# A change to a kernel

A Trainium2 kernel in Tile. Each change is traced through the code before it is run; then its result is given, and at the end why.

## The inputs

From the reference program:

~~~python
D_MODEL = 1024
BATCH = 1
SEQ = 256
DEPTH = 2
GRID_W = 64
CTX_LEN = 256
N_MIXERS = 2
N_HEADS = 16
HEAD_DIM = D_MODEL // N_HEADS
NA_KH = 8
NA_KW = 16
NA_QCB = NA_KW
NA_KCB = 2 * NA_KW
WA_KV_HEADS = 4
WA_GROUPS = N_HEADS // WA_KV_HEADS
WA_WINDOW = 128
WA_BLOCK = 128
D_FF = 2816
FFN_RES = 0.5
ROPE_BASE = 10000.0
N_MOD = 9
ALPHA = (2 * DEPTH) ** 0.25
BETA = (8 * DEPTH) ** -0.25
LN_EPS = 1e-5
NEG_INF = -1e30
N_NA_LAYERS = (DEPTH + 1) // 2
N_WA_LAYERS = DEPTH // 2
SGU_HEADS = 4
SGU_HEAD_DIM = 64
SGU_W = SGU_HEADS * SGU_HEAD_DIM
CHUNK = 128
FNET_GROUPS = 4
FNET_GROUP_DIM = 64
FNET_W = FNET_GROUPS * FNET_GROUP_DIM
MLA_HEADS = 4
QK_NOPE_DIM = 128
QK_ROPE_DIM = 64
QK_DIM = QK_NOPE_DIM + QK_ROPE_DIM
V_DIM = 128
Q_LORA = 256
KV_LORA = 128
MLA_W = MLA_HEADS * V_DIM
Q_BLOCK = 128
ROPE_THETA = 10000.0
OFF_U = 0
OFF_V = OFF_U + SGU_W
OFF_F = OFF_V + SGU_W
OFF_Q = OFF_F + FNET_W
OFF_KV = OFF_Q + Q_LORA
OFF_KR = OFF_KV + KV_LORA
N_EXPERTS = 16
EPS = 1e-6
def setup_inputs(seed=0):
    out = dict(first_inputs(seed))
    for name, value in second_inputs(seed + 1).items():
        if name != "x":
            out[name + "_2"] = value
    return out
def setup_inputs(seed=0):
    import zlib
    import numpy as np
    out = dict(_drawn_inputs(seed))
    spreads = {}
    factors = {'ctx': 3.528,
     'b_mod': 7.356,
     'na_rpb': 8.0,
     'wa_sinks': 8.0,
     'ctx_2': 3.392,
     'b_ada_2': 4.233,
     'sgu_norm_2': 8.0,
     'b_sgu_2': 8.0,
     'q_lora_norm_2': 8.0,
     'kv_lora_norm_2': 8.0,
     'q_norm_2': 8.0,
     'k_norm_2': 8.0}
    for name, (base, spread) in spreads.items():
        noise = np.random.default_rng([zlib.crc32(name.encode()), seed]).standard_normal(out[name].shape)
        drawn = base * np.exp(spread * noise) if base else spread * noise
        out[name] = __import__('jax').numpy.asarray(drawn.astype(out[name].dtype))
    for name, factor in factors.items():
        out[name] = (out[name] * factor).astype(out[name].dtype)
    return out
~~~

## The kernel

This version passes the check below. Parts that the changes do not touch are left out, as marked.

~~~python
from contextlib import ExitStack
import numpy as np
import concourse.bacc as bacc
import concourse.bass as bass
import concourse.tile as tile
from concourse import mybir
from concourse.bass_utils import run_bass_kernel_spmd
F32 = mybir.dt.float32
F32R = mybir.dt.float32r
AF = mybir.ActivationFunctionType
ALU = mybir.AluOpType
AX = mybir.AxisListType.X
P = 128
D = 1024
KT = D // P
NT = 512
HALF = 256
FT = 22
FH = FT // 2
ALPHA = 4.0 ** 0.25
LN_EPS = 1e-5
RMS_EPS = 1e-6
NEG = -1e30
LOWEST = -3e38
QK_SCALE = 192.0 ** -0.5
BLK1 = [(0, l, c) for l in range(2) for c in range(9)]
BLK2 = [(1, l, c) for l in range(2) for c in range(6)]
CHUNKS = BLK1 + BLK2
CI = {c: i for i, c in enumerate(CHUNKS)}
PE_CHUNKS = [(0, 0, 0), (0, 0, 1)]
DV_CHUNKS = [c for c in CHUNKS if c not in PE_CHUNKS]
EARLY = 3
RING = 6, 7, 0, 1, 2, 3, 4, 5
FILLS = [(56, 72), (64, 32)]
def chunk_variants(ch):
    b, l, c = ch
    if l == 1 and ((b == 0 and c > 4) or (b == 1 and c > 1)):
        return (0,)
    return (0, 1)
def is_gate(ch):
    b, l, c = ch
    return c % 3 == 2
def constants():
# ... lines 44 to 52 left out
    out["ropeT"] = np.stack(
        [np.tile(cos64.T, (2, 1)), np.tile(sin64.T, (2, 1))], 1
# ... lines 55 to 80 left out
    out["iota"] = np.tile(np.arange(32, dtype=f), (P, 1))
# ... lines 82 to 89 left out
    def kmajor(w):
        k = w.shape[-2] // P
        w = w.reshape(*w.shape[:-2], k, P, w.shape[-1])
        return np.swapaxes(w, -3, -2)
    def halves(w):
        w = kmajor(w)
        w = w.reshape(*w.shape[:-1], 2, 512)
        return c(np.moveaxis(w, -2, -4))
# ... lines 98 to 177 left out
def build(nc, tc, a, out, es, probe=None, stop=None):
    V, S, G, T = nc.vector, nc.scalar, nc.gpsimd, nc.tensor
    uid = [0]
    def nm(s):
        uid[0] += 1
        return f"{s}_{uid[0]}"
    def pool(name, stack=es, space=None, side="left"):
        kw = {"space": space} if space else {"reuse_waits": "tile", "side": side}
        return stack.enter_context(tc.tile_pool(name=name, bufs=1, **kw))
    cst = pool("cst")
    per = pool("per")
    dn, fb = [None], [None]
    ps = pool("ps", space=bass.MemoryType.PSUM)
# ... lines 191 to 193 left out
    def set_banks(**kw):
        roles.clear()
        roles.update(kw)
    def bank(role):
        ids = roles[role]
        i = turn[role] = (turn.get(role, -1) + 1) % len(ids)
        return ps.tile([P, 512], F32, tag=f"p{ids[i]}", name=nm("p" + role))
    FFN_BANKS = dict(B=(0, 1, 2, 3), A=(4, 5, 6, 7), U0=(4, 5), U1=(6, 7), U2=(0, 1), G=(4, 5), U=(6, 7))
    ATT_BANKS = dict(
        L=(0, 1, 2, 3), B=(0, 1), R=(0, 1), T=(2, 3), A=(4, 5, 6, 7), S=(4, 5, 6), O=(7,),
        U0=(4, 5), U1=(6, 7),
    )
    MIX_BANKS = dict(U0=(4, 5, 6, 7), U1=(4, 5, 6, 7), A=(0, 1, 2, 3), B=(4, 5, 6, 7), H=(4, 5), T=(6, 7), S=(0, 1, 2, 3), O=(4, 5), R=(4, 5), L=(6, 7))
    EXP_BANKS = dict(
        A=(4, 5, 6, 7), B=(0, 1, 2, 3), R=(4, 5, 0, 1), X0=(2, 3), X1=(0, 1),
    )
    set_banks(**FFN_BANKS)
    def const(name, where=None):
        t = (where or cst).tile(list(a[name].shape), F32, name=nm(name))
        nc.sync.dma_start(t, a[name])
        return t
    def mm3(o, lh, ll, rh, rl, start, stop):
        T.matmul(o, lh, rh, start=start, stop=False)
        T.matmul(o, lh, rl, start=False, stop=False)
        T.matmul(o, ll, rh, start=False, stop=stop)
    last_dve = [None]
    ident = const("ident")
    x = [per.tile([P, D], F32, tag=f"x{t}", bufs=1, name=f"x{t}") for t in range(4)]
    mc = cst.tile([P, len(CHUNKS), 2, KT], F32, name="mc")
    def row():
        return dn[0].tile([P, D], F32, tag="raw", bufs=6, name=nm("raw"))
    def raw(src, shape):
        t = row()
        n = int(np.prod(shape))
        v = t[:, :n]
        if len(shape) == 2:
            v = v.rearrange("p (a b) -> p a b", b=shape[1])
        nc.sync.dma_start(v, src)
        return v
    def first_operand():
        new_u()
        uh, ul = uh_ul
        sc = cst.tile([P, 2, KT], F32, tag="affs", bufs=2, name=nm("affs"))
        tags = ["modw", "modw", "modw", "lnr0", "lnr1"]
        bufs = {"modw": 3, "lnr0": 1, "lnr1": 1}
        def modulation(j):
            b = bank("G")[:, :HALF]
            for hf in range(2):
                tag = tags[(2 * j + hf) % 5]
                w = fb[0].tile([P, 4, HALF], F32, tag=tag, bufs=bufs[tag], name=nm("wm"))
# ... lines 244 to 254 left out
            sb = dn[0].tile([P, 512], F32, tag="rt", bufs=2, name=nm("pes"))[:, :HALF]
# ... lines 256 to 265 left out
        def operand(j):
# ... lines 267 to 269 left out
            u32 = dn[0].tile([P, 2, HALF], F32, tag="u32", bufs=2, name=nm("u32"))
# ... lines 271 to 289 left out
    class Dense:
        def __init__(self, stack):
            weights, rest = pool(nm("dw"), stack), pool(nm("dn"), stack)
            self.of = dict.fromkeys(["raw"] + [f"w{i}" for i in range(4)], weights)
            self.rest = rest
        def tile(self, shape, dtype, tag, **kw):
            return self.of.get(tag, self.rest).tile(shape, dtype, tag=tag, **kw)
    def dense(stack):
        dn[0] = Dense(stack)
# ... lines 299 to 304 left out
    silc = fb[0].tile([P, KT, 32], F32, name="silc")
    V.memset(silc, 0.0)
    S.activation(silc[:, :, 0:2], ccol[:, :, 0:2], AF.Silu)
    halfneg = cst.tile([P, 8], F32, name="halfneg")
    last_dve[0] = V.memset(halfneg, -0.5)
    lncol = const("lncol", fb[0])
    zeros = fb[0].tile([P, HALF], F32, name="zeros")
    V.memset(zeros, 0.0)
    cb = {}
    def cond_rows(b):
        for v in range(2):
            t = fb[0].tile([P, D], F32, tag=f"cb{v}", name=nm("cb"))
            nc.scalar.dma_start(t, a["crow"][2 * b + v].partition_broadcast(P))
            S.activation(t, t, AF.Silu)
            cb[(b, v)] = t
    def filler():
        done_rows = set()
        for ch in DV_CHUNKS:
# ... lines 323 to 327 left out
            for j in range(KT):
                w = fb[0].tile([P, D], F32, tag="modw", bufs=3, name=nm("modw"))
                nc.sync.dma_start(w, src[:, j])
                with tc.issue_after(last_dve[0].ins):
                    for v in chunk_variants(ch):
                        junk = fb[0].tile([P, D], mybir.dt.bfloat16, tag="junk", name=nm("junk"))
# ... lines 334 to 347 left out
    def fill(n=1):
        for _ in range(n):
            ch = next(fill_it, None)
            if ch is None:
                if fill_at[0] is not None:
                    fill_done.add(fill_at[0])
                return False
            if fill_at[0] not in (None, ch):
                fill_done.add(fill_at[0])
            fill_at[0] = ch
        return True
    class Pace:
        def __init__(self, total, steps):
            self.total, self.steps, self.at, self.n = total, steps, 0, 0
        def __call__(self, w):
            self.at += w
            while self.n < self.total and self.n * self.steps < self.total * self.at:
                self.n += 1
                fill()
    def need(ch):
        if ch in PE_CHUNKS:
            return
        while ch not in fill_done:
            if not fill():
                break
    def mcol(ch, v, k):
        return mc[:, CI[ch], v, k : k + 1]
    def gate_scratch(ch, nv, role="B"):
        need(ch)
        n = nv * KT
        tb = bank(role)
        T.transpose(tb[:n, :P], mc[:, CI[ch], :nv].rearrange("p v k -> p (v k)"), ident)
        sb = per.tile([2 * KT, P], F32, tag="grs", bufs=1, name=nm("grs"))
        V.tensor_copy(sb[:n], tb[:n, :P])
        scr = dr.tile([nv, KT, P], F32, name=nm("gscr"))
        G.dma_start(scr.rearrange("v a b -> (v a) b"), sb[:n])
        return scr
    def gate_rows(ch, nv, scr=None):
        scr = gate_scratch(ch, nv) if scr is None else scr
        gates = {}
        for v in range(nv):
            gates[v] = per.tile([P, D], F32, tag=f"gate{v}", name=nm("gate"))
            row = scr[v : v + 1].rearrange("o a b -> o (a b)")
            G.dma_start(gates[v], row.to_broadcast([P, D]))
        return gates
    def split(src, on=V):
# ... lines 394 to 396 left out
        w = dn[0].tile([P, 2, 1024], F32R, tag=f"w{i}", bufs=1, name=nm("w"))
# ... lines 398 to 407 left out
    def new_u(n=NT):
        uh_ul[0] = dn[0].tile([P, KT, n], F32R, tag="uh", name=nm("uh"))
        uh_ul[1] = dn[0].tile([P, KT, n], F32R, tag="ul", name=nm("ul"))
    def to_u(src, v, sc, sh, uh, ul, role=None, c0=None):
        c0 = v * HALF if c0 is None else c0
        c1 = c0 + HALF
        for kk in range(KT // 2):
# ... lines 415 to 423 left out
            u32 = dn[0].tile([P, 2, HALF], F32, tag="u32", bufs=2, name=nm("u32"))
            for k2 in range(2):
# ... lines 426 to 428 left out
                )
            ks = slice(2 * kk, 2 * kk + 2)
            V.tensor_copy(uh[:, ks, c0:c1], u32)
            V.tensor_tensor(
                ul[:, ks, c0:c1], u32, uh[:, ks, c0:c1].bitcast(F32), ALU.subtract
            )
    def ffn_affine(b, l, c_sh, ln=None):
        sc = cst.tile([P, 2, KT], F32, tag="affs", bufs=2, name=nm("affs"))
        sh = cst.tile([P, 2, KT], F32, tag="affh", bufs=2, name=nm("affh"))
# ... lines 438 to 447 left out
    def project(units, lhs, toks, evac, tag="A", tail=1, each=None, between=None):
        units = list(units)
        banks = {}
        toks = list(toks)
        if tail == 4 and len(toks) == 2:
            tail = 2
        step = len(toks) // 2 if tail > 1 else 2
        pairs = [toks[i : i + step] for i in range(0, len(toks), step)]
        n_head = max(0, len(units) - tail)
        def run(i, w, ks, ts):
            wh, wl = w
            n = wh.shape[-1]
            for t in ts:
                if i == 0:
                    banks[t] = bank(tag)
                for kk, k in enumerate(ks):
                    lh, ll = lhs(k, t)
                    mm3(
                        banks[t][:, :n],
                        lh,
                        ll,
                        wh[:, kk],
                        wl[:, kk],
                        start=(i == 0 and kk == 0),
                        stop=(i == len(units) - 1 and kk == len(ks) - 1),
                    )
                if i == len(units) - 1:
                    evac(t, banks[t][:, :n])
        for i in range(n_head):
            w, ks = units[i]()
            run(i, w, ks, toks)
            if each:
                each()
        last = [units[i]() for i in range(n_head, len(units))]
        for j, ts in enumerate(pairs):
            if between:
                between(j)
            for i, (w, ks) in enumerate(last):
                run(n_head + i, w, ks, ts)
    def wunits(src, nk, per_split):
        n = int(src.shape[-1])
        def unit(s0, s1):
            return lambda: (split(raw(src[:, s0:s1], (s1 - s0, n))), range(s0, s1))
        return [unit(s0, min(nk, s0 + per_split)) for s0 in range(0, nk, per_split)]
    def residual(gates, coef, alpha, dh, add=G):
        def evac(t, y):
            sl = slice(dh * 512, dh * 512 + 512)
            tmp = dn[0].tile([P, 512], F32, tag="rt", bufs=2, name=nm("rt"))
            V.scalar_tensor_tensor(tmp, y, coef, gates[t // 2][:, sl], ALU.mult, ALU.mult)
            if alpha is None:
                add.tensor_tensor(x[t][:, sl], x[t][:, sl], tmp, ALU.add)
            else:
                V.scalar_tensor_tensor(
                    x[t][:, sl], x[t][:, sl], alpha, tmp, ALU.mult, ALU.add
                )
        return evac
    def ln_tile(t, st):
        mv = per.tile([P, 2], F32, tag="mv", bufs=4, name=nm("mv"))
        V.bn_aggr(mv, st)
        V.tensor_scalar(mv[:, 1:2], mv[:, 1:2], LN_EPS, None, ALU.add)
        root = G.tensor_tensor(mv[:, 1:2], mv[:, 1:2], halfneg[:, 0:1], ALU.pow)
        V.tensor_scalar(x[t], x[t], mv[:, 0:1], mv[:, 1:2], ALU.subtract, ALU.mult)
        return root
    def stats(t, dh, st):
        V.bn_stats(st[:, dh], x[t][:, dh * 512 : dh * 512 + 512])
    def ln_rows(ln):
        r = []
        for j in range(2):
            t = fb[0].tile([P, D], F32, tag=f"lnr{j}", name=nm("lnr"))
            G.dma_start(t, a["lnrow"][ln, j].partition_broadcast(P))
            r.append(t)
        return r
    def ln_finish(t, rows, eng=G):
        eng.tensor_tensor(x[t], x[t], rows[0], ALU.mult)
        eng.tensor_tensor(x[t], x[t], rows[1], ALU.add)
# ... lines 523 to 526 left out
        def part(v):
            roots = [ln_tile(t, sts[t]) for t in (2 * v, 2 * v + 1)]
            to_u(x, v, sc, sh, uh, ul)
            return roots[-1]
        last = part(0)
        def rest():
            with tc.issue_after((part(1) if len(toks) > 2 else last).ins):
                for t in toks:
                    ln_finish(t, rows)
        return rest
    def ffn(l, j, toks, rest, fills, beside=None):
# ... lines 538 to 542 left out
        with ExitStack() as st:
            gp = pool(nm("gp"), st)
            sts = {t: per.tile([P, 2, 6], F32, tag="st", bufs=8, name=nm("st")) for t in toks}
            c_sh = 0 if j == 0 else 6
            gates = None
            for fh in range(2):
# ... lines 549 to 551 left out
                def part(f, w, o, cols):
                    for k in range(KT):
                        mm3(
                            o[:, cols],
                            w[0][:, k],
                            w[1][:, k],
                            uh[:, k, cols],
                            ul[:, k, cols],
                            start=k == 0,
                            stop=k == KT - 1,
                        )
                def finish(f):
                    pa, pv = accs.pop(f)
                    sa = gp.tile([P, NT], F32, tag="sa", bufs=2, name=nm("sa"))
                    S.activation(sa[:, :n], pa[:, :n], AF.Silu)
                    V.tensor_tensor(sa[:, :n], sa[:, :n], pv[:, :n], ALU.mult)
                    gh = gp.tile([P, NT], F32R, tag="gh", bufs=FH, name=nm("gh"))
                    gl = gp.tile([P, NT], F32R, tag="gl", bufs=FH, name=nm("gl"))
                    S.activation(gh[:, :n], sa[:, :n], AF.Copy)
                    V.tensor_tensor(gl[:, :n], sa[:, :n], gh[:, :n].bitcast(F32), ALU.subtract)
                    gts[f % FH] = (gh, gl)
                def weights(f, on=V):
                    return [
                        split(raw(a["ffin"][fi, f, :, i * D : (i + 1) * D], (KT, P)), on)
                        for i in range(2)
                    ]
# ... lines 578 to 597 left out
                elif fh == 0:
                    lead = []
                    for f in fs[:2]:
                        ws = weights(f)
                        accs[f] = (bank("B"), bank("B"))
                        for i in range(2):
                            part(f, ws[i], accs[f][i], slice(0, HALF))
                        lead.append((f, ws))
                    rest()
                    for f, ws in lead:
                        if nv == 2:
                            for i in range(2):
                                part(f, ws[i], accs[f][i], slice(HALF, NT))
                        finish(f)
                    fs = fs[2:]
# ... lines 613 to 625 left out
                    def evac(t, y):
                        res(t, y)
                        if fh == 1:
                            stats(t, dh, sts[t])
# ... lines 630 to 649 left out
    def __init__(self, d):
        self.__dict__.update(d)
def first_block(env):
    e = Env(env)
    nc, a, V, S, G, T, nm, bank, per = e.nc, e.a, e.V, e.S, e.G, e.T, e.nm, e.bank, e.per
# ... lines 655 to 674 left out
    for j in range(2):
        rows.append(e.row())
        nc.scalar.dma_start(rows[j], a["lnrow"][5, j].partition_broadcast(P))
    for t in range(2):
        mv = e.per.tile([P, 2], F32, tag="mv", bufs=4, name=nm("mv"))
# ... lines 680 to 684 left out
def second_context(e):
    for t in (2, 3):
        e.nc.scalar.dma_start(e.x[t], e.a["ctx2"][(t - 2) * P : (t - 1) * P])
    sc, sh = e.ffn_affine(1, 0, 0)
    e.to_u({t: normed(e, e.row(), t) for t in (2, 3)}, 1, sc, sh, *e.uh_ul, role="U2")
    e.mix_affine[0] = sc, sh
def softmax_rows(e, pool, rows, sinks=None, scale=1.0):
    V, S, nm, per = e.V, e.S, e.nm, e.per
    n = len(rows)
    st = per.tile([P, 5, n], F32, tag="sm", bufs=6, name=nm("sm"))
    outs = []
    for i, (s, bias) in enumerate(rows):
        w = int(s.shape[-1])
        p = pool.tile(
# ... lines 699 to 712 left out
        else:
            V.tensor_reduce(m, s, AX, ALU.max)
        outs.append(p)
    V.tensor_scalar(st[:, 1], st[:, 0], -scale, None, ALU.mult)
    for i, ((s, bias), p) in enumerate(zip(rows, outs)):
        S.activation(p, s if bias is None else p, AF.Exp, bias=st[:, 1, i : i + 1],
                     scale=scale, accum_out=st[:, 3, i : i + 1])
# ... lines 720 to 728 left out
def transpose_probs(e, pt, outs, nkb):
    V, S, T = e.V, e.S, e.T
    for qt, p in enumerate(outs):
        b = e.bank("T").rearrange("p (a b) -> p a b", a=4)
        for kb in range(nkb):
            T.transpose(b[:, kb], p[:, kb * P : kb * P + P], e.ident)
        cp = V.tensor_copy if qt == 0 else S.copy
        cp(pt[:, :, qt * P : qt * P + P], b[:, :nkb])
ROWS = [slice(0, 64), slice(64, 128)]
def head_parts(e, pool, src, tag, scale, keys, bufs=1):
    V, S, nm = e.V, e.S, e.nm
    n = int(src.shape[-1])
    def tile(i):
        return pool.tile([P, n], F32R, tag=f"{tag}{i}", bufs=bufs, name=nm("hp"))
    hi = [tile(j) for j in range(2)]
    lo = tile(2) if keys else None
    for j in range(2):
        r, o = ROWS[j], ROWS[1 - j]
        S.activation(hi[j][r], src[r], AF.Copy, scale=scale)
        h = hi[j][r].bitcast(F32)
        if keys:
            V.tensor_copy(hi[j][o], hi[j][r])
            V.tensor_tensor(lo[r], src[r], h, ALU.subtract)
        else:
            V.scalar_tensor_tensor(hi[j][o], src[r], scale, h, ALU.mult, ALU.subtract)
    return hi, lo
def attend_rows(e, pool, q, k, bias, sinks, with_ctx):
    T = e.T
    kh, kl = k
    def dot(b, j, qc, kc):
        r = ROWS[j]
        T.matmul(b, q[j][:, qc], kh[j][:, kc], start=True, stop=False)
        T.matmul(b, q[j][r, qc], kl[r, kc], start=False, stop=True)
    lat, sk = [], []
    for j in range(2):
        for qt in range(2):
            b = e.bank("S")
            dot(b, j, slice(qt * P, qt * P + P), slice(0, NT))
            lat.append((b, bias(j, qt)))
            sk.append(sinks(j) if sinks else None)
    jobs = [(softmax_rows(e, pool, lat, sk if sinks else None), 0, 4)]
    if with_ctx:
        ctx = []
        for j in range(2):
            b = e.bank("S").rearrange("p (a b) -> p a b", a=2)
            for qt in range(2):
                c0 = HALF + qt * P
                dot(b[:, qt], j, slice(c0, c0 + P), slice(HALF, NT))
                ctx.append((b[:, qt], None))
        jobs.append((softmax_rows(e, pool, ctx), 2, 2))
    return jobs
def attend_values(e, jobs, v, vcol, o):
    T = e.T
    rs = ROWS
    for outs, k0, nkb in jobs:
        pts = []
        for j in range(2):
            pt = e.fb[0].tile([P, 4, HALF], F32, tag="modw", bufs=3, name=e.nm("pt"))
            transpose_probs(e, pt[:, :nkb], outs[2 * j : 2 * j + 2], nkb)
            pts.append(pt)
        c = slice(0, HALF) if k0 == 0 else slice(HALF, NT)
        for kb in range(nkb):
            for j in range(2):
                T.matmul(
                    o[rs[j], c], v[k0 + kb][:, vcol(j)], pts[j][:, kb],
                    start=kb == 0, stop=kb == nkb - 1, tile_position=(0, 64 * j),
                )
def head_outputs(e, pool, n):
    oh, ol = e.uh_ul
    kept = pool.tile([P, KT - 1, n], F32, name=e.nm("kept"))
    def split(k, o):
        e.S.activation(oh[:, k, :n], o, AF.Copy)
        e.V.tensor_tensor(ol[:, k, :n], o, oh[:, k, :n].bitcast(F32), ALU.subtract)
    def take(k, o):
        if k >= KT - 1:
            split(k, o)
            return
        e.V.tensor_copy(kept[:, k], o)
        if k == KT - 2:
            for i in range(KT - 1):
                split(i, kept[:, i])
    return take
def neighborhood(e, rest):
    nc, a, V, S, G, T, nm, per = e.nc, e.a, e.V, e.S, e.G, e.T, e.nm, e.per
    uh, ul = e.uh_ul
    with ExitStack() as st:
        pool = e.pool(nm("na"), st)
        take = head_outputs(e, pool, NT)
        def lhs(k, t):
            return uh[:, k, t * P : t * P + P], ul[:, k, t * P : t * P + P]
        def values(dh):
            v = [pool.tile([P, 512], F32, tag=f"v{t}", name=nm("v")) for t in range(4)]
            e.project(
                e.wunits(a["nav"][dh], KT, 2), lhs, range(4),
                lambda t, y: S.copy(v[t], y),
            )
            return v
        vals, qks, rows = {}, {}, {}
        def qk_weights(hp):
            return [
                e.split(e.raw(a["naqk"][hp, :, i * D : (i + 1) * D], (KT, P)))
                for i in range(2)
            ]
        def products(b, w, c):
            for k in range(KT):
                e.mm3(b[:, c], w[0][:, k], w[1][:, k], uh[:, k, c], ul[:, k, c],
                      k == 0, k == KT - 1)
        def close_qk(hp, bs):
            q = head_parts(e, pool, bs[0], "q", 0.125, False)[0]
            qks[hp] = q, head_parts(e, pool, bs[1], "k", 1.0, True)
        def project_qk(hp):
            ws = qk_weights(hp)
            bs = [e.bank("B") for _ in range(2)]
            for i in range(2):
                products(bs[i], ws[i], slice(0, NT))
            close_qk(hp, bs)
        def score(hp):
            bt = e.fb[0].tile([P, 2, 2, HALF], F32, tag=f"lnr{hp % 2}", name=nm("nab"))
            for rq in range(4):
                nc.scalar.dma_start(
                    bt[64 * (rq % 2) : 64 * (rq % 2) + 64, rq // 2],
                    a["nabias"][:, 2 * hp : 2 * hp + 2, 3 - rq : 7 - rq],
                )
            q, k = qks.pop(hp)
            rows[hp] = attend_rows(e, pool, q, k, lambda j, qt: bt[:, qt, j], None, True)
        def finish(hp):
            o = e.bank("O")
            attend_values(
                e, rows.pop(hp), vals[hp // 4],
                lambda j: slice((2 * (hp % 4) + j) * 64, (2 * (hp % 4) + j) * 64 + 64), o,
            )
            take(hp, o)
        lead = []
        for hp in range(2):
            ws = qk_weights(hp)
            bs = [e.bank("L") for _ in range(2)]
            for i in range(2):
                products(bs[i], ws[i], slice(0, HALF))
            lead.append((ws, bs))
        rest()
        for hp, (ws, bs) in enumerate(lead):
            for i in range(2):
                products(bs[i], ws[i], slice(HALF, NT))
            if hp == 0:
                close_qk(0, bs)
        vals[0] = values(0)
        score(0)
        for hp in range(KT):
            if hp == 0:
                close_qk(1, lead[1][1])
            elif hp + 1 < KT:
                project_qk(hp + 1)
            if hp == 4:
                vals[1] = values(1)
            finish(hp)
            if hp + 1 < KT:
                score(hp + 1)
    return close_attention(e, 0, a["nao"], uh, ul, range(4))
def close_attention(e, l, wo, oh, ol, toks):
    gates = e.gate_rows((0, l, 5), len(toks) // 2)
    sts = {t: e.per.tile([P, 2, 6], F32, tag="st", bufs=8, name=e.nm("st")) for t in toks}
    def lhs(k, t):
        return oh[:, k, t * P : t * P + P], ol[:, k, t * P : t * P + P]
    for dh in range(2):
        res = e.residual(gates, 1.0, ALPHA, dh)
        def evac(t, y):
            res(t, y)
            e.stats(t, dh, sts[t])
        e.project(e.wunits(wo[dh], KT, 2), lhs, toks, evac, tail=4 if dh else 1)
    return sts
def window(e, rest):
    nc, a, V, S, G, T, nm, per = e.nc, e.a, e.V, e.S, e.G, e.T, e.nm, e.per
    uh, ul = e.uh_ul
    with ExitStack() as st:
        pool = e.pool(nm("wa"), st)
        v = [pool.tile([P, HALF], F32, name=nm("v")) for _ in range(4)]
        take = head_outputs(e, pool, HALF)
        rope = pool.tile([P, 2, HALF], F32, name=nm("rope"))
        nc.scalar.dma_start(rope, a["ropeT"])
        rot = pool.tile([P, P], F32, name=nm("rot"))
        nc.scalar.dma_start(rot, a["rot"])
        mask = pool.tile([P, 2, HALF], F32, name=nm("mask"))
        nc.scalar.dma_start(mask, a["wamask"])
        sink = pool.tile([P, 16], F32, name=nm("sink"))
        nc.scalar.dma_start(sink, a["sinks"][0].partition_broadcast(P))
        def lhs(k, t):
            return uh[:, k, t * P : t * P + P], ul[:, k, t * P : t * P + P]
        def evac(t, y):
            S.copy(v[t], y)
        def roped(b, n):
            t = e.dn[0].tile([P, NT], F32, tag="rt", bufs=2, name=nm("roped"))[:, :n]
            S.copy(t, b[:, :n])
            rb = e.bank("R")
            T.matmul(rb[:, :HALF], rot, t[:, :HALF], start=True, stop=True)
            tmp = pool.tile([P, HALF], F32, tag="rtmp", bufs=2, name=nm("rtmp"))
            V.tensor_tensor(tmp, rb[:, :HALF], rope[:, 1], ALU.mult)
            V.tensor_tensor(t[:, :HALF], t[:, :HALF], rope[:, 0], ALU.mult)
            V.tensor_tensor(t[:, :HALF], t[:, :HALF], tmp, ALU.add)
            return t
        ks, qs, rows = [], {}, {}
        def tile_weights(m):
            return e.split(e.raw(a["waqk"][m // 2, :, (m % 2) * D : (m % 2 + 1) * D], (KT, P)))
        def products(b, w, c):
            for k in range(KT):
                e.mm3(b[:, c], w[0][:, k], w[1][:, k], uh[:, k, c], ul[:, k, c],
                      k == 0, k == KT - 1)
        def project_tile(m):
            w = tile_weights(m)
            b = e.bank("B")
            products(b, w, slice(0, HALF))
            qs[m - 2] = head_parts(e, pool, roped(b, HALF), "q", 0.125, False, 2)[0]
        def score(i):
            rows[i] = attend_rows(
                e, pool, qs.pop(i), ks[i // 4], lambda j, qt: mask[:, qt],
                lambda j: sink[:, 2 * i + j : 2 * i + j + 1], False,
            )
        def finish(i):
            o = e.bank("O")
            attend_values(
                e, rows.pop(i), v,
                lambda j: slice((2 * (i // 4) + j) * 64, (2 * (i // 4) + j) * 64 + 64), o,
            )
            take(i, o[:, :HALF])
        lead = []
        for m in range(4):
            lead.append((tile_weights(m), e.bank("L")))
            products(lead[m][1], lead[m][0], slice(0, HALF))
        rest()
        for m in range(2):
            w, b = lead[m]
            products(b, w, slice(HALF, NT))
            ks.append(head_parts(e, pool, roped(b, NT), f"k{m}", 1.0, True))
        for m in range(2):
            qs[m] = head_parts(e, pool, roped(lead[2 + m][1], HALF), "q", 0.125, False, 2)[0]
        e.project(e.wunits(a["wav"], KT, 4), lhs, range(4), evac)
        score(0)
        for i in range(KT):
            if i + 2 < KT:
                project_tile(i + 4)
            if i + 1 < KT:
                score(i + 1)
            finish(i)
    return close_attention(e, 1, a["wao"], uh, ul, range(2))
def rms_scale(e, src, n, dst=None, junk=None):
    V, S, G, nm, per = e.V, e.S, e.G, e.nm, e.per
    r = per.tile([P, 1], F32, tag="rms", bufs=8, name=nm("rms")) if dst is None else dst
    S.activation(junk, src, AF.Square, accum_out=r)
    V.tensor_scalar(r, r, 1.0 / n, RMS_EPS, ALU.mult, ALU.add)
    G.tensor_tensor(r, r, e.halfneg[:, 0:1], ALU.pow)
    return r
def second_block(env):
    e = Env(env)
    nc, a, V, S, G, T, nm, per = e.nc, e.a, e.V, e.S, e.G, e.T, e.nm, e.per
    x = e.x
    e.nprob = {512: 4, 256: 4}
    for l in range(2):
        with ExitStack() as es:
            early = e.pool(nm("early"), es, side="right") if l else None
            e.nprob[256] = 2 + 2 * (1 - l)
            with ExitStack() if l else e.dense_first as ds:
                if l:
                    e.dense(ds)
                scr, started = mixers(e, l, early)
            experts(e, l, early, scr, started)
        if e.stop in (f"e{l}", f"ec{l}"):
            break
def local(e, pool, name):
    t = pool.tile(list(e.a[name].shape), F32, name=e.nm(name))
    e.nc.scalar.dma_start(t, e.a[name])
    return t
def normed(e, xh, t):
    r = rms_scale(e, e.x[t], D, junk=xh)
    e.V.tensor_scalar(xh, e.x[t], r, None, ALU.mult)
    return xh
def rope_rows(e, pool, z, tt):
    V, nm = e.V, e.nm
    zv = z.rearrange("p h (a b c) -> p h a b c", a=2, b=2)
    tmp = e.dn[0].tile([P, 4, 4, 32], F32, tag="u32", bufs=2, name=nm("rope"))
    tv = tmp.rearrange("p w h (a c) -> p w h a c", a=2)
    for pa in range(2):
        cs = [
            e.ropeM[:, tt, i, pa][:, None, :].to_broadcast([P, 4, 16]) for i in range(2)
        ]
        x1, x2 = zv[:, :, pa, 0], zv[:, :, pa, 1]
        V.tensor_tensor(tv[:, 0, :, pa], x1, cs[0], ALU.mult)
        V.tensor_tensor(tv[:, 1, :, pa], x2, cs[1], ALU.mult)
        V.tensor_tensor(tv[:, 2, :, pa], x1, cs[1], ALU.mult)
        V.tensor_tensor(tv[:, 3, :, pa], x2, cs[0], ALU.mult)
    V.tensor_tensor(zv[:, :, :, 0], tv[:, 0], tv[:, 1], ALU.subtract)
    V.tensor_tensor(zv[:, :, :, 1], tv[:, 2], tv[:, 3], ALU.add)
def mixers(e, l, early):
    nc, a, V, S, G, T, nm, per = e.nc, e.a, e.V, e.S, e.G, e.T, e.nm, e.per
    x = e.x
    e.set_banks(**e.MIX_BANKS)
    full = range(4) if l == 0 else range(2)
    nv = len(full) // 2
    with ExitStack() as st:
        pool = e.pool(nm("mx"), st, side="right")
        e.dftn = local(e, pool, "dftn")
        e.dftd = local(e, pool, "dftd")
        e.ropeM = local(e, pool, "ropeM")
        if l == 0:
            sc, sh = e.mix_affine[0]
            us = [[u[:, :, v * HALF : v * HALF + HALF] for u in e.uh_ul] for v in range(2)]
        else:
            sc, sh = e.ffn_affine(1, l, 0)
            e.new_u(HALF)
            both = early.tile([P, 2, KT, HALF], F32R, tag="big", bufs=EARLY, name=nm("uc"))
            us = [e.uh_ul, [both[:, 0], both[:, 1]]]
        def rows_of(v, place):
            with e.tc.high_priority():
                return {t: normed(e, place(t), t) for t in (2 * v, 2 * v + 1)}
        def operand(v):
            xh = rows_of(v, lambda t: e.row()) if l else first_rows
            with e.tc.high_priority():
                e.to_u(xh, v, sc, sh, *us[v], c0=0)
        if l == 0:
            first_rows = rows_of(
                0, lambda t: per.tile([P, D], F32, tag=f"gate{t}", name=nm("row"))
            )
        norm = pool.tile([P, 256], F32, name=nm("sgun"))
        nc.scalar.dma_start(norm, a["sgun"][l].partition_broadcast(P))
        qkn = pool.tile([P, 2, 192], F32, name=nm("qkn"))
        nc.scalar.dma_start(qkn, a["qkn"][l].partition_broadcast(P))
        wsgu = pool.tile([P, 4, P], F32, name=nm("wsgu"))
        nc.scalar.dma_start(wsgu, a["wsgu"][l])
        bsgu = pool.tile([P, 4], F32, name=nm("bsgu"))
        nc.scalar.dma_start(bsgu, a["bsgu"][:, l])
        qlora = pool.tile([P, 2], F32, name=nm("qlora"))
        nc.scalar.dma_start(qlora, a["qlora"][:, l])
        kvlora = pool.tile([P, 1], F32, name=nm("kvlora"))
        nc.scalar.dma_start(kvlora, a["kvlora"][:, l : l + 1])
        def lhs(k, t):
            c = slice(t % 2 * P, t % 2 * P + P)
            return tuple(u[:, k, c] for u in us[t // 2])
        gel, fr = {}, {}
        def evac_a(t, y):
            g = pool.tile([P, 512], F32, tag="prob512", bufs=e.nprob[512], name=nm("gel"))
            S.activation(g, y, AF.Gelu_apprx_tanh)
            gel[t] = g
        def evac_b(t, y):
            f = pool.tile([P, 256], F32, tag="prob256", bufs=e.nprob[256], name=nm("fr"))
            V.tensor_copy(f, y)
            fr[t] = f
        cq = pool.tile([P, 2, nv * HALF], F32, name=nm("cq"))
        ckv = pool.tile([P, NT], F32, name=nm("ckv"))
        krs, kss = {}, {}
        def evac_c(t, y):
            w = e.dn[0].tile([P, 512], F32, tag="rt", bufs=2, name=nm("cw"))[:, :448]
            kr = pool.tile([P, 64], F32, tag="kr", bufs=4, name=nm("kr"))
            ks = pool.tile([P, 1], F32, tag="ks", bufs=4, name=nm("ks"))
            S.activation(w[:, 384:], y[:, 384:], AF.Square, accum_out=ks)
            V.tensor_copy(kr, y[:, 384:])
            krs[t], kss[t] = kr, ks
            parts = [(256, 384, 128, 2)]
            if t in full:
                parts = [(0, 256, 256, 0)] + parts
            b = e.bank("T")
            for c0, c1, n, slot in parts:
                r = rms_scale(e, y[:, c0:c1], n, junk=w[:, c0:c1])
                V.tensor_scalar(w[:, c0:c1], y[:, c0:c1], r, None, ALU.mult)
                for i in range((c1 - c0) // P):
                    T.transpose(
                        b[:, (slot + i) * P : (slot + i + 1) * P],
                        w[:, c0 + i * P : c0 + (i + 1) * P], e.ident,
                    )
            tok = slice(t * P, t * P + P)
            if t in full:
                for i in range(2):
                    V.tensor_scalar(
                        cq[:, i, tok], b[:, i * P : i * P + P], qlora[:, i : i + 1],
                        None, ALU.mult,
                    )
            V.tensor_scalar(ckv[:, tok], b[:, 256:384], kvlora, None, ALU.mult)
        order = [2, 3, 0, 1]
        held = []
        def between(j):
            if l or j:
                operand(1 - j)
            if j:
                for t, y in held:
                    evac_c(t, y)
        e.project(
            e.wunits(a["winc"][l], KT, 2), lhs, order,
            lambda t, y: evac_c(t, y) if t < 2 else held.append((t, y)), tail=4, between=between,
        )
        wuq = [e.raw(a["wuq"][l, :, k], (768,)) for k in range(2)]
        wukv = e.raw(a["wukv"][l], (D,))
        cat = []
        def to_cat(k, cols, src):
            w = int(src.shape[-1])
            S.activation(cat[0][:, k, cols], src, AF.Copy)
            V.tensor_tensor(
                cat[1][:, k, cols], src, cat[0][:, k, cols].bitcast(F32), ALU.subtract
            )
        qT = pool.tile([P, 6, nv * HALF], F32, name=nm("qT"))
        kT = pool.tile([P, 6, NT], F32, name=nm("kT"))
        vals, spare = {}, [None]
        def heads(t, nope, ropes, rope_ss, gain, dstT, rope_src):
            nv4 = nope.rearrange("p (h d) -> p h d", h=4)
            z = pool.tile([P, 768], F32, tag="z", bufs=2, name=nm("z"))
            zn = z[:, :512].rearrange("p (h d) -> p h d", h=4)
            zr = z[:, 512:].rearrange("p (h d) -> p h d", h=4)
            ss = per.tile([P, 2, 4], F32, tag="ss", bufs=4, name=nm("ss"))
            S.activation(z[:, :512], nope, AF.Square)
            V.tensor_reduce(ss[:, 0], zn, AX, ALU.add)
            if rope_src is None:
                S.activation(z[:, 512:], ropes, AF.Square)
                V.tensor_reduce(ss[:, 1], zr, AX, ALU.add)
                V.tensor_tensor(ss[:, 0], ss[:, 0], ss[:, 1], ALU.add)
            else:
                V.tensor_scalar(ss[:, 0], ss[:, 0], rope_ss, None, ALU.add)
            V.tensor_scalar(ss[:, 0], ss[:, 0], 1.0 / 192, RMS_EPS, ALU.mult, ALU.add)
            G.tensor_tensor(ss[:, 0], ss[:, 0], e.halfneg[:, 0:4], ALU.pow)
            for h in range(4):
                V.scalar_tensor_tensor(
                    zn[:, h], nv4[:, h], ss[:, 0, h : h + 1], qkn[:, gain, :P],
                    ALU.mult, ALU.mult,
                )
                rs = rope_src if rope_src is not None else ropes[:, h * 64 : h * 64 + 64]
                V.scalar_tensor_tensor(
                    zr[:, h], rs, ss[:, 0, h : h + 1], qkn[:, gain, P:],
                    ALU.mult, ALU.mult,
                )
            if t < 2:
                rope_rows(e, pool, zr, t)
            for g in range(2):
                b = e.bank("T")
                for i in range(3):
                    s = 3 * g + i
                    T.transpose(b[:, i * P : i * P + P], z[:, s * P : s * P + P], e.ident)
                S.copy(
                    dstT[:, 3 * g : 3 * g + 3, t * P : t * P + P],
                    b[:, :384].rearrange("p (i c) -> p i c", i=3),
                )
        def head_tile(t):
            tok = slice(t * P, t * P + P)
            kn, kvv = e.bank("H"), e.bank("H")
            T.matmul(kn, ckv[:, tok], wukv[:, :512], start=True, stop=True)
            T.matmul(kvv, ckv[:, tok], wukv[:, 512:], start=True, stop=True)
            if l == 0:
                vt = pool.tile([P, 512], F32, tag="vt", bufs=4, name=nm("vt"))
            else:
                if t % 2 == 0:
                    spare[0] = per.tile([P, D], F32, tag=f"x{2 + t // 2}", bufs=1, name=nm("vt"))
# ... lines 1174 to 1186 left out
        def sgu(t):
            g = gel[t]
            vn = e.dn[0].tile([P, 256], F32, tag="u32", bufs=2, name=nm("vn"))
# ... lines 1190 to 1192 left out
            for h in range(4):
                T.matmul(
                    zb[:, h * 64 : h * 64 + 64], wsgu[:, h], vn[:, h * 64 : h * 64 + 64],
                    start=True, stop=True,
                )
            for h in range(4):
# ... lines 1199 to 1207 left out
        def dft(v, m):
# ... lines 1209 to 1215 left out
            ab = e.dn[0].tile([P, 2, 256], F32, tag="u32", bufs=2, name=nm("ab"))
# ... lines 1217 to 1222 left out
        def score(h, v):
            rp, rr = 4 + h // 2, slice(64 * (h % 2), 64 * (h % 2) + 64)
            keys = slice(0, NT) if v == 0 else slice(HALF, NT)
            nk = 512 if v == 0 else 256
            sc = []
            for qt in range(2):
                tok = slice((2 * v + qt) * P, (2 * v + qt + 1) * P)
                b = e.bank("S")
                T.matmul(b[:, :nk], qT[:, h, tok], kT[:, h, keys], start=True, stop=False)
                T.matmul(b[:, :nk], qT[rr, rp, tok], kT[rr, rp, keys], start=False, stop=True)
                sc.append((b[:, :nk], None))
            rows[(h, v)] = softmax_rows(e, pool, sc, scale=QK_SCALE)
        def values(h, v):
            nkb = 4 - 2 * v
            where, tag = (per, f"gate{h % 2}") if l else (pool, "pt")
            pt = where.tile([P, D], F32, tag=tag, bufs=2 - l, name=nm("pt"))
# ... lines 1239 to 1268 left out
        def lhs2(k, t):
            return tuple(c[:, k, t * P : t * P + P] for c in cat)
        for dh in range(2):
# ... lines 1272 to 1275 left out
            if dh == 0:
                route_half(
                    e, started[0], *started[3:], 0,
                    lambda v, kk: e.dn[0].tile([P, 2, HALF], F32, tag="u32", bufs=2, name=nm("u")),
                )
    return later, started
def experts(e, l, early, scr, started):
# ... lines 1283 to 1287 left out
    with ExitStack() as st:
        slots = [e.pool(nm("big"), st) for _ in range(6 if l else 8)]
# ... lines 1290 to 1293 left out
        def room(kind, i, shape, dtype):
            p = px if kind == "xs" else pool
            return p.tile([P] + shape, dtype, tag=f"{kind}{i}", bufs=1, name=nm(kind))
        gcol = [pool.tile([P, 4], F32, name=nm("gcol")) for _ in range(nv)]
        def big(src, cuts=1):
            where = ring[turn[0] % len(ring)]
            turn[0] += 1
            t = where.tile([P, 4096], F32, tag="big", bufs=ring.count(where), name=nm("big"))
            n = 4096 // cuts
            for i in range(cuts):
                nc.sync.dma_start(t[:, i * n : i * n + n], src[:, i * n : i * n + n])
            return t
        def gate_up(g, before=None):
# ... lines 1307 to 1331 left out
        for g in range(4):
# ... lines 1333 to 1335 left out
            for v in range(nv):
                hd = pool.tile([P, 512], F32, tag="row", bufs=rows, name=nm("hd"))
# ... lines 1338 to 1342 left out
                h = pool.tile([P, 4, P], F32, tag=f"hT{v}", bufs=1, name=nm("hT"))
                V.tensor_copy(h.rearrange("p a b -> p (a b)"), b)
                hT.append(h)
            for dh in range(2):
                py = [e.bank("B") for _ in range(nv)]
# ... lines 1348 to 1361 left out
                for v in reversed(range(nv)):
                    gc = gcol[v][:, g : g + 1]
                    yh = pool.tile([P, 512], F32R, tag="row", bufs=rows, name=nm("yh"))
                    yl = pool.tile([P, 512], F32R, tag="row", bufs=rows, name=nm("yl"))
# ... lines 1366 to 1369 left out
                    for tt in range(2):
                        b = e.bank("B")
                        lt = selT[v][:, g, tt * P : tt * P + P]
                        T.matmul(b, lt, yh, start=True, stop=False)
                        T.matmul(b, lt, yl, start=False, stop=True)
                        t = 2 * v + tt
                        tmp = pool.tile([P, 512], F32, tag="row", bufs=rows, name=nm("tmp"))
# ... lines 1377 to 1380 left out
def route_start(e, l, nv, pool):
    a, V, T, nm = e.a, e.V, e.T, e.nm
    sc, sh = e.ffn_affine(1, l, 3)
    z = pool.tile([P, 768], F32, tag="z", bufs=2, name=nm("wrt"))
# ... lines 1385 to 1389 left out
    base = e.per.tile([P, 2, 16], F32, tag="base", bufs=1, name=nm("base"))
    shift = e.mc[:, CI[(1, l, 3)]]
    for v in range(nv):
        prod = e.dn[0].tile([P, 2, HALF], F32, tag="u32", bufs=2, name=nm("prod"))
# ... lines 1394 to 1399 left out
    flat = base.rearrange("p v c -> p (v c)")[:, : 16 * nv]
    T.matmul(bb[:, : 16 * nv], ones, flat, start=True, stop=True)
    V.tensor_copy(flat, bb[:, : 16 * nv])
    return sc, sh, base, [e.bank("L") for _ in range(nv)], wrt, scaled
# ... lines 1404 to 1430 left out
def choose(e, p2, l, nv, room, xs, selT, gcol, started):
# ... lines 1432 to 1436 left out
    ones = p2.tile([P, P], F32, name=nm("ones"))
# ... lines 1438 to 1444 left out
    rms = p2.tile([P, nv, 2], F32, name=nm("rms"))
# ... lines 1446 to 1453 left out
    logit = p2.tile([P, nv, 2, 16], F32, name=nm("logit"))
# ... lines 1455 to 1466 left out
    mx = p2.tile([P, 3, nv, 2], F32, name=nm("mx"))
# ... lines 1468 to 1472 left out
    aff = p2.tile([P, 2, 2, 16], F32, name=nm("aff"))
# ... lines 1474 to 1486 left out
    top = p2.tile([32, 8], F32, name=nm("top"))
# ... lines 1488 to 1496 left out
    mask = p2.tile([P, 2, 32], F32, name=nm("mask"))
# ... lines 1498 to 1500 left out
    for tt in range(2):
        o = pb[:, tt * 32 : tt * 32 + 32]
        if tt:
            T.matmul(o, ones, mask[:, 0], start=True, stop=False)
        T.matmul(o, upper, mask[:, tt], start=tt == 0, stop=True)
    pos = p2.tile([P, 2, 32], F32, name=nm("pos"))
    pf = pos.rearrange("p t c -> p (t c)")
    V.tensor_scalar(pf, flat, -1000.0, 1000.0, ALU.mult, ALU.add)
    V.tensor_tensor(pf, pf, pb[:, :64], ALU.add)
    def exact(kp, later=None):
        for v in range(nv):
            p = parts[(v, kp)] = room("xs", 4 * v + kp, [2, 4, P], F32R)
            for tt in range(2):
                r = rms[:, v, tt : tt + 1]
                xt = x[2 * v + tt][:, kp * HALF : kp * HALF + HALF]
                xt = xt.rearrange("p (a b) -> p a b", a=2)
                hi, lo = p[:, :, 2 * tt], p[:, :, 2 * tt + 1]
                S.activation(hi, xt, AF.Copy, scale=r)
                with e.tc.issue_after(later) if later else ExitStack():
                    V.scalar_tensor_tensor(lo, xt, r, hi.bitcast(F32), ALU.mult, ALU.subtract)
    exact(0)
    for v in range(nv):
        for tt in range(2):
            s = p2.tile([P, 16, 32], F32R, tag="sel", bufs=2 * nv, name=nm("sel"))
# ... lines 1525 to 1529 left out
    def gather(v, kp):
        bs = []
        for k2 in range(2):
            b = e.bank(f"X{v}")
            for i in range(4):
                T.matmul(
                    b, parts[(v, kp)][:, k2, i], sel[(v, i // 2)], start=i == 0, stop=i == 3,
                )
            bs.append(b)
        dst = xs[(v, kp)] = room("xs", 4 * v + kp, [2, 512], F32)
        for k2, b in enumerate(bs):
# ... lines 1541 to 1547 left out
    def back(v):
        selT[v] = room("selT", v, [4, 256], F32R)
        for g in range(4):
# ... lines 1551 to 1558 left out
            gt = p2.tile([P, 16], F32, tag="gt", bufs=2, name=nm("gt"))
            V.tensor_tensor(gt, gb[:, :16], own[:, g], ALU.mult)
            V.tensor_reduce(gcol[v][:, g : g + 1], gt, AX, ALU.add)
    def finish():
        for v in range(nv):
            back(v)
    return gather, finish
def kernel(**inputs):
    a = lay_out({k: np.asarray(v) for k, v in inputs.items()})
    nc = bacc.Bacc("TRN2", target_bir_lowering=False, num_devices=1)
    aps = {
        k: nc.dram_tensor("in_" + k, v.shape, F32, kind="ExternalInput").ap()
        for k, v in a.items()
    }
    out = nc.dram_tensor("out", (256, D), F32, kind="ExternalOutput").ap()
# ... lines 1574 to 1579 left out
~~~

## The check

Each version is built for the chip and then run in the instruction-level simulator with its race detector on. The run must end, and the outputs must be finite and agree with the reference within bounds. A version can fail by a data race, a semaphore race, a deadlock, NaN or inf, wrong values, a read of memory that it has not written, or a refusal by the build. The simulator fills memory that was never written with NaN and refuses most reads of bytes that still belong to an earlier tile. Tile gives a tile its slot at its first write; tiles of one tag take their slots in the order in which the code first writes them, while other ready work may be reordered; a deadlock over slots is found when the kernel is built.

## Change 1, to the kernel above

~~~diff
--- before.py
+++ after.py
@@ -949,17 +949,18 @@
                 lambda j: slice((2 * (i // 4) + j) * 64, (2 * (i // 4) + j) * 64 + 64), o,
             )
             take(i, o[:, :HALF])
-        lead = []
-        for m in range(4):
-            lead.append((tile_weights(m), e.bank("L")))
+        lead = {}
+        for m in (2, 3, 0, 1):
+            lead[m] = tile_weights(m), e.bank("L")
             products(lead[m][1], lead[m][0], slice(0, HALF))
         rest()
         for m in range(2):
             w, b = lead[m]
             products(b, w, slice(HALF, NT))
-            ks.append(head_parts(e, pool, roped(b, NT), f"k{m}", 1.0, True))
         for m in range(2):
             qs[m] = head_parts(e, pool, roped(lead[2 + m][1], HALF), "q", 0.125, False, 2)[0]
+        for m in range(2):
+            ks.append(head_parts(e, pool, roped(lead[m][1], NT), f"k{m}", 1.0, True))
         e.project(e.wunits(a["wav"], KT, 4), lhs, range(4), evac)
         score(0)
         for i in range(KT):
~~~

### Trace

1. Inventory.
- Hunk line 1: `lead` becomes a dict filled in the order `(2, 3, 0, 1)`. This touches the calls to `tile_weights` (tags `raw`, `w0..w3`) and `bank("L")` (banks 0,1,2,3), and the first-half `products`.
- Hunk line 2: `ks.append(head_parts(...))` leaves the loop holding the second-half `products`.
- Hunk line 3: a new loop after the `qs` loop builds `ks`. This touches `roped` (tag `rt`, bufs 2; tag `rtmp`, bufs 2; bank role `R`=(0,1)) and the tags `q0,q1` and `k00..k12`.

2. Keys and indices. The four trips store `lead[2]`, `lead[3]`, `lead[0]` and `lead[1]`. Readers after that loop are `w, b = lead[m]` for m=0,1, `lead[2 + m][1]` giving keys 2,3, and `lead[m][1]` for 0,1. Each tuple is (weights, bank), matching the stored pair. `tile_weights(2)` reads `waqk[1]` columns 0..1023 and `tile_weights(0)` reads `waqk[0]` columns 0..1023, so contents still follow m. `ks` is appended for m=0 then m=1, so `ks[i // 4]` selects as before.

3. Which banks? `neighborhood` takes four `L` banks (two hp, two each), so its turn ends at 3 and `window` starts at 0. That gives lead[2]=p0, lead[3]=p1, lead[0]=p2, lead[1]=p3. The printed code takes `R` before this point nowhere, so its first pick is p0.

4. Can an `R` tile need a bank whose holder is read only later? Trips of `roped`:
- q0: `S.copy(t, b[:, :n])` reads p0, then `rb` takes p0. The old tile's last reader is that copy.
- q1: the copy reads p1, then `rb` takes p1. The same holds.
- k0: the copy reads p2, and `rb` takes p0. The holder is q0's `rb`, last read by its `V.tensor_tensor(tmp, rb...)`, emitted earlier.
- k1: the copy reads p3, and `rb` takes p1, last held by q1's `rb`, read earlier.
No cycle. This depends on both halves of the change. With the old order of `lead`, q0's `rb` would want p0 while lead[0] still awaited its k read. The reordered loop puts the q banks at p0,p1, so that case does not arise.

5. Are the k banks complete when read? `products(b, w, slice(HALF, NT))` for m=0,1 precedes both q and k evacuation and writes columns 256..511 of p2 and p3. `roped(b, NT)` then reads 512 columns, all written. The second-half group's start clears the written bits of the bank but not data, as the Trainium skill's PSUM page says. The first-half group ended at k=KT-1, so its sums stay. The q banks hold only columns 0..255, and `roped(..., HALF)` reads just those.

6. Do the weights of 0 and 1 survive `rest()`? The body of `split` is partly left out; its printed tile is `tag=f"w{i}"`, bufs=1, and `Dense` lists w0..w3. Four calls fill four tags if i cycles through them; the choosing line is not shown. No fifth split stands between the first and the second-half products. Keys 0,1 are now the last two taken, so reuse by `wav` or `project_tile` comes after their reads. The count of splits is unchanged at four, so later tags keep their positions.

7. Could `rest()` now wait on a held bank? Its `to_u` body is partly left out; the roles shown for v=0,1 are U0=(4,5) and U1=(6,7). Banks 0..3 are held across `rest()` both before and after the change, so no new bank is held there.

8. Slots of `rt`. Four tiles q0,q1,k0,k1 rotate over two slots. k0's `t` waits for q0's `head_parts` reads, which are emitted earlier; k1's waits on q1's. `rtmp` is consumed by the add within each call.

9. Slots of the operands. `qs[0]` and `qs[1]` fill the two bufs of `q0`/`q1`. The third appears in `project_tile(4)`, after `score(0)` popped and read the first. `k0*` and `k1*` are distinct tags with bufs=1, written once each before `score(0)`. At i=3 `score(4)` switches to `ks[1]`, written long before.

10. Later banks. After the block, p0/p1 end with the k `rb` tiles and p2/p3 with k products, all read. `T`=(2,3) in `score`/`finish` and `B`=(0,1) in `project_tile` find finished holders. Role turns advance by the same counts: L four, R four. `wav` uses A=(4..7), untouched.

11. Engines and legality. No operand shape, dtype or engine changes: PSUM is read by Scalar and Vector, and the matmul operands in SBUF are the same. Every access is to a pool tile, so each dependency is tracked. Arithmetic per element is identical.

12. Weighing. No fault appears. The riskiest new access is q0's `rb` on p0 while the k products wait unread; it is closed by `for m in (2, 3, 0, 1)`, which puts those products in p2 and p3. The forecast is a pass.

Verdict before the run: it passes the check (chance of passing: 95 in 100).

### Result

The version passed the check.

## Why change 1 passed

A near version deadlocked:

~~~text
DeadlockException: Deadlock detected!
Tile affs_2857_15900 (needed by I-15902, InstTensorScalarPtr from kernel.py::440) is waiting for a slot of tag 'affs' of pool 'cst' (bufs=2); all of that tag's slots are held by affs_2235_12462, affs_2564_14453.
Tile affh_2858_15901 (needed by I-15903, InstTensorCopy from kernel.py::442) is waiting for a slot of tag 'affh' of pool 'cst' (bufs=2); all of that tag's slots are held by affh_2236_12463, affh_2565_14454.
Tile pR_2000_11202 (needed by I-11203, InstMatmult from kernel.py::922) is waiting for a slot of tag 'p0' of pool 'ps' (bufs=1); all of that tag's slots are held by pL_1979_11003.
[cut]
~~~

From that version to this one:

~~~diff
--- before.py
+++ after.py
@@ -958,7 +958,8 @@
             w, b = lead[m]
             products(b, w, slice(HALF, NT))
-            ks.append(head_parts(e, pool, roped(b, NT), f"k{m}", 1.0, True))
         for m in range(2):
             qs[m] = head_parts(e, pool, roped(lead[2 + m][1], HALF), "q", 0.125, False, 2)[0]
+        for m in range(2):
+            ks.append(head_parts(e, pool, roped(lead[m][1], NT), f"k{m}", 1.0, True))
         e.project(e.wunits(a["wav"], KT, 4), lhs, range(4), evac)
         score(0)
~~~

`bank("L")` hands out p0 to p3 in call order, so `for m in (2, 3, 0, 1)` puts the q products of `lead[2]` and `lead[3]` in p0 and p1, and the k products in p2 and p3. `roped` takes `e.bank("R")`, which rotates over (0, 1), each tag having one slot. The first `R` tile is therefore p0, and it can only be taken once the product in p0 has been read by `S.copy(t, b[:, :n])`.

The version keeps this right by evacuating `roped(lead[2 + m][1], HALF)` before the new loop with `roped(lead[m][1], NT)`. q0 and q1 empty p0 and p1 and then reuse them; k0 and k1 read p2 and p3 and reuse p0 and p1, whose `rb` tiles are already consumed.

The near version has the same `lead` order but leaves `ks.append(...)` in the first loop. There k0 copies p2 and its `rb` asks for p0, still held by q0's product, whose only reader is emitted later. That reader, q0's `S.copy`, cannot run ahead: it writes a third tile of tag `rt` (bufs=2), and the first two are those of k0 and k1, with k0's waiting to be read by the very matmul that wants p0, and k1's by the one that wants p1, still held by q1's product, whose own `S.copy` would write a fourth. The message is cut before any `rt` line, so this last link is read from the code. The message states this: `pR_2000_11202` waits for tag `p0`, held by `pL_1979_11003`. The `affs` and `affh` entries are likely work stalled behind it. The deciding rule, that a tile waits while its tag's only slot is held, is shown by the message; the banks come from the code's rotation.

On a chip. No chip run of this version is shown, and a pass in the simulator leaves that open.

The trace in hindsight. Step 4 decided it: it walked all four `roped` calls with their banks and said the result needs both the order of `lead` and the order of evacuation. The near run confirms half of that pairing; its other claim, the old `lead` order with q first, is not run but follows from the same count.

Step 10 is false in a detail: "`T`=(2,3) in `score`/`finish`". Only `finish` takes `T`, through `transpose_probs`; `score` takes `S`=(4,5,6). The conclusion stands. The recounts of steps 2, 3, 8 and 9 hold. Step 6 rests partly on the unshown choice of `i` in `split`, and step 7 on the partly unshown `to_u`; the pass settles both for the build and the simulator.

To carry over. When single-slot PSUM tiles held across a phase are allocated or drained in a new order, walk each drain with its bank and check that any scratch tile it takes falls on a bank whose holder has already been read.
